# A change to a kernel

A Trainium2 kernel in Tile. Each change is traced through the code before it is run; then its result is given, and at the end why.

## The inputs

From the reference program:

~~~python
D_MODEL = 1024
BATCH = 1
SEQ = 1024
DEPTH = 1
CHUNK = 64
Q_BLOCK = 128
GLA_HEADS = 4
GLA_DK = 128
GLA_DV = 256
GLA_LOWRANK = 16
GLA_GATE_TEMP = 16.0
MLA_HEADS = 8
MLA_Q_LORA = 384
MLA_KV_LORA = 256
MLA_NOPE = 128
MLA_ROPE = 64
MLA_V = 128
ROPE_THETA = 10000.0
D_FF = ((8 * D_MODEL // 3 + 255) // 256) * 256
NORM_EPS = 1e-6
IN_SPLITS = (
    GLA_HEADS * GLA_DK,
    GLA_HEADS * GLA_DK,
    GLA_HEADS * GLA_DV,
    GLA_HEADS * GLA_DV,
    GLA_LOWRANK,
    MLA_Q_LORA,
    MLA_KV_LORA,
    MLA_ROPE,
)
D_IN = sum(IN_SPLITS)
GLA_WIDTH = GLA_HEADS * GLA_DV
MLA_WIDTH = MLA_HEADS * MLA_V
kernel_name = "hybrid_gla_mla_gated_sandwich_block"
_drawn_inputs = setup_inputs
def setup_inputs(seed: int = 0) -> dict:
    key = jax.random.key(seed)
    ks = jax.random.split(key, 24)
    f32 = jnp.float32
    def w(k, shape, fan_in):
        return jax.random.normal(k, shape, f32) * (fan_in ** -0.5)
    def gain(k, dim):
        return 1.0 + 0.02 * jax.random.normal(k, (DEPTH, dim), f32)
    x = jax.random.normal(ks[0], (BATCH, SEQ, D_MODEL), f32)
    offsets = jax.random.randint(ks[1], (BATCH, 1), 0, 4096, dtype=jnp.int32)
    positions = offsets + jnp.arange(SEQ, dtype=jnp.int32)[None, :]
    return {
        "x": x,
        "positions": positions,
        "pre_mix_norm": gain(ks[2], D_MODEL),
        "w_in": w(ks[3], (DEPTH, D_MODEL, D_IN), D_MODEL),
        "w_a2": w(ks[4], (DEPTH, GLA_LOWRANK, GLA_HEADS * GLA_DK), GLA_LOWRANK),
        "b_a2": 0.1 * jax.random.normal(ks[5], (DEPTH, GLA_HEADS * GLA_DK), f32),
        "gla_norm": gain(ks[6], GLA_DV),
        "w_o_gla": w(ks[7], (DEPTH, GLA_WIDTH, D_MODEL), GLA_WIDTH),
        "q_norm": gain(ks[8], MLA_Q_LORA),
        "w_uq": w(ks[9], (DEPTH, MLA_Q_LORA, MLA_HEADS * (MLA_NOPE + MLA_ROPE)), MLA_Q_LORA),
        "kv_norm": gain(ks[10], MLA_KV_LORA),
        "w_ukv": w(ks[11], (DEPTH, MLA_KV_LORA, MLA_HEADS * (MLA_NOPE + MLA_V)), MLA_KV_LORA),
        "w_o_mla": w(ks[12], (DEPTH, MLA_WIDTH, D_MODEL), MLA_WIDTH),
        "w_gate": w(ks[13], (DEPTH, D_MODEL, 2 * D_MODEL), D_MODEL),
        "b_gate": 0.02 * jax.random.normal(ks[14], (DEPTH, 2 * D_MODEL), f32),
        "w_out": w(ks[15], (DEPTH, D_MODEL, D_MODEL), D_MODEL),
        "post_mix_norm": gain(ks[16], D_MODEL),
        "pre_ffn_norm": gain(ks[17], D_MODEL),
        "w_ffn_gate": w(ks[18], (DEPTH, D_MODEL, D_FF), D_MODEL),
        "w_ffn_up": w(ks[19], (DEPTH, D_MODEL, D_FF), D_MODEL),
        "w_ffn_down": w(ks[20], (DEPTH, D_FF, D_MODEL), D_FF),
        "post_ffn_norm": gain(ks[21], D_MODEL),
    }
def setup_inputs(seed=0):
    import zlib
    import numpy as np
    out = dict(_drawn_inputs(seed))
    spreads = {}
    factors = {'gla_norm': 27.216,
     'q_norm': 8.0,
     'kv_norm': 8.0,
     'b_gate': 8.0,
     'post_mix_norm': 3.474,
     'pre_ffn_norm': 3.449,
     'post_ffn_norm': 16.398,
     'b_a2': 3.849}
    for name, (base, spread) in spreads.items():
        noise = np.random.default_rng([zlib.crc32(name.encode()), seed]).standard_normal(out[name].shape)
        drawn = base * np.exp(spread * noise) if base else spread * noise
        out[name] = __import__('jax').numpy.asarray(drawn.astype(out[name].dtype))
    for name, factor in factors.items():
        out[name] = (out[name] * factor).astype(out[name].dtype)
    return out
~~~

## The kernel

This version passes the check below. Parts that the changes do not touch are left out, as marked.

~~~python
import math
from contextlib import ExitStack
import concourse.bass as bass
import concourse.tile as tile
from concourse import mybir
F32 = mybir.dt.float32
F32R = mybir.dt.float32r
I32 = mybir.dt.int32
AF = mybir.ActivationFunctionType
ALU = mybir.AluOpType
AX = mybir.AxisListType
PSUM = bass.MemoryType.PSUM
DRAM = bass.MemoryType.DRAM
P = 128
D = 1024
KD = D // P
S = 1024
NT = S // P
H2 = 512
HEADS_A = 4
DV = 256
HEADS_B = 8
CQ = 3
CKV = 2
NOPE = 128
ROPE = 64
DFF = 2816
KF = DFF // P
EPS = 1e-6
MASKED = -3.0e38
INV_FREQ_BITS = [
# ... lines 32 to 36 left out
G_PRE, G_PM, G_PF, G_PO, G_Q, G_KV, G_GLA, G_BG, G_INV, G_ONE = 0, 8, 16, 24, 32, 35, 37, 39, 55, 56
G_N = 57
C_ID, C_ONES, C_REV, C_CH = 0, 128, 256, 384
C_N = 386
NU = 34
NH = 14
NRAW = 6
NW = 7
def body(tc, a, out):
    nc = tc.nc
    act, dve, pe, pool, dma = nc.scalar, nc.vector, nc.tensor, nc.gpsimd, nc.sync.dma_start
    ctx = ExitStack()
    cp = ctx.enter_context(tc.tile_pool(name="cp", bufs=1))
    sp = ctx.enter_context(tc.tile_pool(name="sp", bufs=1))
    pp = ctx.enter_context(tc.tile_pool(name="pp", bufs=1, space=PSUM))
    dp = ctx.enter_context(tc.tile_pool(name="dp", bufs=1, space=DRAM))
    cnt = [0]
    def nm(s):
        cnt[0] += 1
        return f"{s}_{cnt[0]}"
    def U(shape, dt=F32, name="u"):
        return sp.tile(shape, dt, tag="u", name=nm(name), bufs=NU)
    def Hf(name="h", dt=F32, shape=(P, H2)):
        return sp.tile(list(shape), dt, tag="h", name=nm(name), bufs=NH)
    def A(shape=(P, 2, H2), name="pA"):
        return pp.tile(list(shape), F32, tag="A", name=nm(name), bufs=2)
    def B(shape=(P, H2), name="pB"):
        return pp.tile(list(shape), F32, tag="B", name=nm(name), bufs=4)
    def tiny(n, name="ty"):
        return sp.tile([P, n], F32, tag="tiny", name=nm(name), bufs=16)
    def mm(o, l, r, start, stop, skip=False):
        pe.matmul(o, l, r, start=start, stop=stop, skip_group_check=skip)
    def mm3(o, l, r, first, last, skip=False):
        mm(o, l[0], r[0], first, False, skip)
        mm(o, l[0], r[1], False, False, skip)
        mm(o, l[1], r[0], False, last, skip)
    def split(src, h, l):
        act.copy(h, src)
        dve.tensor_tensor(l, src, h.bitcast(F32), op=ALU.subtract)
    def wraw(src):
        n = src.shape[-1]
        raw = sp.tile([P, H2], F32, tag="raw", name=nm("raw"), bufs=NRAW)[:, :n]
        dma(raw, src)
        return raw
    def wop(src):
        n = src.shape[-1]
        h = sp.tile([P, H2], F32R, tag="wh", name=nm("wh"), bufs=NW)[:, :n]
        l = sp.tile([P, H2], F32R, tag="wl", name=nm("wl"), bufs=NW)[:, :n]
        split(src, h, l)
        return h, l
    def wload(src, n=P):
        res = []
        w = src.shape[-1]
        for c in range(0, w, H2):
            e = min(w, c + H2)
            h, l = wop(wraw(src[:, c:e]))
            for k in range((e - c) // n):
                res.append((h[:, k * n:(k + 1) * n], l[:, k * n:(k + 1) * n]))
        return res
    def cols(t, sl):
        return t[0][:, sl], t[1][:, sl]
    def proj(o, w, acts, sl):
        for kt, t in enumerate(acts):
            mm3(o, w[kt], cols(t, sl), kt == 0, kt == len(acts) - 1)
    HS = [slice(0, 512), slice(512, 1024)]
    ALL = slice(0, H2)
    def run(gen, n=1):
        if gen is not None:
            for _ in range(n):
                if next(gen, None) is None:
                    return
    def finish(gen):
        for _ in gen:
            pass
    bg = []
    def back(n=1):
        while bg and n > 0:
            if next(bg[0], None) is None:
                bg.pop(0)
            else:
                n -= 1
    cst = cp.tile([P, C_N], F32, name="cst")
    gn = cp.tile([P, G_N], F32, name="gn")
# ... lines 120 to 122 left out
    mhalf = cp.tile([P, 1], F32, name="mhalf")
    pool.memset(mhalf, -0.5)
    def g(c):
        return gn[:, c:c + 1]
    def rpow(dst, src, n):
        pool.tensor_tensor(dst, src, mhalf.broadcast_to([P, n]), op=ALU.pow)
    def norm(sq, dim, want_tok=None):
        pst = B(name="p_nrm1")
        for j in range(4):
            mm(pst[:, 2 * j:2 * j + 2], sq[:, j * P:(j + 1) * P], ones[:, 0:2], True, True)
        v = tiny(4)
        dve.tensor_scalar(v, pst[:, 0:8:2], 1.0 / dim, EPS, op0=ALU.mult, op1=ALU.add)
        r = tiny(4) if want_tok is None else want_tok
        rpow(r, v, 4)
        dg = Hf("dg")
        for j in range(4):
            dve.tensor_scalar(dg[:, j * P:(j + 1) * P], ident, r[:, j:j + 1], None, op0=ALU.mult)
        pb = B(name="p_nrm2")
        mm(pb, ones, dg, True, True)
        rb = Hf("rb")
        act.copy(rb, pb)
        return rb
    csD = dp.tile([2, 32, 1024], F32, name="csD")
    cnD = dp.tile([5, P, 1024], F32, name="cnD")
    kpD = dp.tile([2, P, 1024], F32, name="kpD")
    ogD = dp.tile([8, P, 1024], F32, name="ogD")
    gaD = dp.tile([8, P, 1024], F32, name="gaD")
    maD = dp.tile([8, P, 1024], F32, name="maD")
    gbD = dp.tile([8, P, 1024], F32, name="gbD")
    omD = dp.tile([8, P, 1024], F32, name="omD")
    x1D = dp.tile([2, 8, P, H2], F32, name="x1D")
    fD = dp.tile([2, KF, P, H2], F32, name="fD")
    def rotary():
        R = lambda: Hf("rr", F32, (P, 256))
        pos = Hf("pos", I32, (P, 256))
        dma(pos, a["pos"])
        MAGIC = 1.5 * 2 ** 23
        TWO_PI = 2 * math.pi
        PI1 = math.floor(TWO_PI * 2 ** 12) / 2 ** 12
        PI2 = math.floor((TWO_PI - PI1) * 2 ** 28) / 2 ** 28
        PI3 = TWO_PI - PI1 - PI2
        def rnd(src, scale):
            t, o = R(), R()
            dve.tensor_scalar(t, src, scale, MAGIC, op0=ALU.mult, op1=ALU.add)
            dve.tensor_scalar(o, t, MAGIC, None, op0=ALU.subtract)
            return o
        def fma(n, c, add):
            o = R()
            dve.scalar_tensor_tensor(o, n, c, add, op0=ALU.mult, op1=ALU.add)
            return o
        def turns(m, step):
            c = (step / TWO_PI) % 1.0
            c = c - round(c)
            ch = round(c * 2 ** 12) / 2 ** 12
            f = R()
            dve.tensor_scalar(f, m, ch, None, op0=ALU.mult)
            r = rnd(f, 1.0)
            o = R()
            dve.tensor_tensor(o, f, r, op=ALU.subtract)
            return fma(m, c - ch, o)
        def wrap(v):
            n = rnd(v, 1.0 / TWO_PI)
            v = fma(n, -PI1, v)
            v = fma(n, -PI2, v)
            return fma(n, -PI3, v)
# ... lines 188 to 194 left out
        r1 = fma(m2, -2.0 ** 20, ang)
        t2 = turns(m2, 2.0 ** 20)
        yield 1
        m1 = rnd(r1, 2.0 ** -8)
        r0 = fma(m1, -2.0 ** 8, r1)
        t1 = turns(m1, 2.0 ** 8)
        yield 1
        tf = R()
        dve.tensor_tensor(tf, t2, t1, op=ALU.add)
        r0 = wrap(r0)
# ... lines 205 to 222 left out
    sq = U([P, 1024], name="sq")
    for kt in range(KD):
# ... lines 225 to 232 left out
        for t in range(NT):
            mm3(kout[t], (h[:, t * P:(t + 1) * P], l[:, t * P:(t + 1) * P]), wk, kt == 0, kt == KD - 1)
        if kt == 0:
            act.activation(sq, x, AF.Square)
        else:
            s2 = U([P, 1024], name="s2")
            act.activation(s2, x, AF.Square)
            dve.tensor_tensor(sq, sq, s2, op=ALU.add)
        xs.append(x)
        xg.append((h, l))
        if kt > 0:
            back()
    rtok = cp.tile([P, NT], F32, name="rtok")
    kF = [U([P, 2, H2], name="kF") for _ in range(4)]
    for t in range(4, 8):
        act.copy(kF[t // 2][:, t % 2], kps[t - 2])
    for t2 in range(2):
        act.copy(kF[t2], kps[t2])
    rb = [norm(sq[:, HS[j]], D, rtok[:, 4 * j:4 * j + 4]) for j in range(2)]
    wha = wload(a["wha"])
    hps = A(name="p_ha")
    for kt in range(KD):
        for j in range(2):
            mm3(hps[:, j], wha[kt], cols(xg[kt], HS[j]), kt == 0, kt == KD - 1)
    back(10)
    hn = []
    for kt in range(KD):
        t = xs[kt]
        for j in range(2):
            dve.scalar_tensor_tensor(t[:, HS[j]], t[:, HS[j]], g(G_PRE + kt), rb[j], op0=ALU.mult, op1=ALU.mult)
        h, l = U([P, 1024], F32R, "hnh"), U([P, 1024], F32R, "hnl")
        split(t, h, l)
        hn.append((h, l))
    haS = U([P, 1024], F32R, "haS")
    pool.memset(haS[0:64].bitcast(F32), 0.0)
    kraw = U([P, 1024], name="kraw")
    hat = U([P, 1024], name="hat")
    for j in range(2):
        dve.tensor_tensor(hat[64:128, HS[j]], hps[64:128, j], rb[j][64:128], op=ALU.mult)
        dve.tensor_tensor(kraw[0:64, HS[j]], hps[0:64, j], rb[j][0:64], op=ALU.mult)
    act.activation(haS[64:128], hat[64:128], AF.Identity, bias=gn[64:128, G_ONE:G_ONE + 1])
    haT = U([P, 1024], F32R, "haT")
    act.copy(haT[96:128], hat[96:128])
    dve.tensor_tensor(haS[96:128], hat[96:128], haT[96:128].bitcast(F32), op=ALU.subtract)
    wa = wop(wraw(a["wa"]))
    rev = cp.tile([P, P + 2], F32R, name="rev")
    act.copy(rev, cst[:, C_REV:C_REV + P + 2])
    dec = cp.tile([P, HEADS_A, NT, 2], F32, name="dec")
    decp = B((P, HEADS_A, NT, 2), "p_decp")
    def decays():
        tc.keep_in_program_order(act.preload_act_table_set("natural_log_exp_and_others"))
        for t in range(NT):
# ... lines 285 to 296 left out
            rv = B(name="p_rv")
            mm(rv, rev[:, :P], lh, True, False)
            mm(rv, rev[:, :P], ll, False, True)
            for hh in range(HEADS_A):
                csl = slice(hh * P, (hh + 1) * P)
                mm(decp[:, hh, t], lh[:, csl], rev[:, P:P + 2], True, False)
                mm(decp[:, hh, t], ll[:, csl], rev[:, P:P + 2], False, True)
            e = Hf("e")
            act.activation(e, rv, AF.Exp, scale=1.0 / 16.0)
            kf = kF[t // 2][:, t % 2]
            dve.scalar_tensor_tensor(kf, kf, rtok[:, t:t + 1], e, op0=ALU.mult, op1=ALU.mult)
            yield 1
        act.activation(dec, decp, AF.Exp, scale=1.0 / 16.0)
    craw = [U([P, 1024], name="craw") for _ in range(CQ + CKV)]
    csq = [U([P, 1024], name="csq") for _ in range(2)]
    def latent_tile(m):
        w = wload(a["wc"][m])
        ps = A(name="p_c")
        for j in range(2):
            proj(ps[:, j], w, hn, HS[j])
        latent_evict(m, ps)
    def latent_evict(m, ps):
        i = 0 if m < CQ else 1
        psf = ps.rearrange("p a b -> p (a b)")
        act.copy(craw[m], psf)
        if m in (0, CQ):
            act.activation(csq[i], psf, AF.Square)
        else:
            t = U([P, 1024], name="ct")
            act.activation(t, psf, AF.Square)
            dve.tensor_tensor(csq[i], csq[i], t, op=ALU.add)
    def latent_norm(i):
        m0, n, gcol = ((0, CQ, G_Q), (CQ, CKV, G_KV))[i]
        for j in range(2):
            rb = norm(csq[i][:, HS[j]], n * P)
            yield 1
            for m in range(n):
                t = craw[m0 + m][:, HS[j]]
                dve.scalar_tensor_tensor(t, t, g(gcol + m), rb, op0=ALU.mult, op1=ALU.mult)
            yield 1
        for m in range(n):
            dma(cnD[m0 + m], craw[m0 + m])
    dgen = decays()
    ws = [wload(a["wc"][m]) for m in range(2)]
    pss = [A(name="p_c") for _ in range(2)]
    for kt in range(KD):
        for m in range(2):
            for j in range(2):
                mm3(pss[m][:, j], ws[m][kt], cols(hn[kt], HS[j]), kt == 0, kt == KD - 1)
    run(dgen, 2)
    for m in range(2):
        latent_evict(m, pss[m])
        run(dgen, 2)
    for m in range(2, CQ + CKV):
        latent_tile(m)
        run(dgen, 4)
        if m == CQ - 1:
            bg.append(latent_norm(0))
        back(2)
    finish(dgen)
    bg.append(latent_norm(1))
    def rot_tables():
        c = U([P, 1024], name="cos")
        s = U([P, 1024], name="sin")
        for q in range(4):
            dma(c[32 * q:32 * q + 32], csD[0])
            dma(s[32 * q:32 * q + 32], csD[1])
        act.mul(s[0:64], s[0:64], -1.0)
        return c, s
    def rotary_key():
        for j in range(2):
# ... lines 368 to 383 left out
            for i, t in enumerate((kph, kpl)):
                for q in range(4):
                    src = slice(32 * (q // 2), 32 * (q // 2) + 32)
                    dma(kpD[i, 32 * q:32 * q + 32, HS[j]], t[src].bitcast(F32))
            yield 1
    bg.append(rotary_key())
    kdm = [[U([P, NT, P], F32R, "kdm") for _ in range(2)] for _ in range(2)]
    qm = [[U([P, NT, P], F32R, "qm") for _ in range(2)] for _ in range(2)]
# ... lines 392 to 396 left out
    QS = P ** -0.5
    def gla_gate(hd, gs):
        wg = [wload(a["wg"][2 * hd + j]) for j in range(2)]
        for hh in range(2):
            for j in range(2):
                pg = B(name="p_g")
                for kt in range(KD):
                    mm3(pg, wg[j][kt], cols(hn[kt], HS[hh]), kt == 0, kt == KD - 1)
                    if kt == 3:
                        yield 1
                act.activation(gs[j][:, HS[hh]], pg, AF.Silu)
                yield 1
    def gla_scan(hd, vh, gs, og):
        state = [None]
        oT = [None]
        o = {}
        def kvp(t):
            v = (vh[t // 4][0][:, t % 4], vh[t // 4][1][:, t % 4])
            kv = B((P, 2, DV), "p_kv")
            for e in range(2):
                mm3(kv[:, e], (kdm[e][0][:, t], kdm[e][1][:, t]), v, True, True)
            s2 = Hf("st", F32, (P, 2, DV))
            for e in range(2):
                if state[0] is None:
                    dve.tensor_copy(s2[:, e], kv[:, e])
                else:
                    dve.scalar_tensor_tensor(s2[:, e], state[0], dec[:, hd, t, e:e + 1], kv[:, e], op0=ALU.mult, op1=ALU.add)
                state[0] = s2[:, e]
# ... lines 425 to 444 left out
        def tr(t, osc):
            if t % 4 == 1:
                oT[0] = A(name="p_oT")
            for i in range(2):
                for j in range(2):
                    c0 = ((t - 1 + i) % 4) * P
                    pe.transpose(oT[0][:, j, c0:c0 + P], osc[:, i, j * P:(j + 1) * P], ident)
            if t % 4 == 3:
                hsl = HS[t // 4]
                for j in range(2):
                    dve.scalar_tensor_tensor(og[j][:, hsl], oT[0][:, j], g(G_GLA + j), gs[j][:, hsl], op0=ALU.mult, op1=ALU.mult)
        cur = kvp(0)
        yield 1
        todo = None
        for t in range(NT):
            nxt = kvp(t + 1) if t + 1 < NT else None
            r = out(t, *cur)
            yield 1
            if r is not None:
                if todo is not None:
                    tr(*todo)
                todo = (t, r)
            cur = nxt
        yield 1
        tr(*todo)
    for hd in range(HEADS_A):
        w = wload(a["wq"][hd])
        ps = A(name="p_q")
        for j in range(2):
            proj(ps[:, j], w, hn, HS[j])
            back()
        pv = ps.rearrange("p a (t e c) -> p (a t) e c", t=4, e=2)
        for e in range(2):
            csl = slice(64 * e, 64 * e + 64)
            act.activation(qm[e][0][:, :, csl], pv[:, :, e], AF.Copy, scale=QS)
            dve.scalar_tensor_tensor(qm[e][1][:, :, csl], pv[:, :, e], QS, qm[e][0][:, :, csl].bitcast(F32), op0=ALU.mult, op1=ALU.subtract)
        wv = wload(a["wv"][hd], DV)
        vh = [(U([P, 4, DV], F32R, "vh"), U([P, 4, DV], F32R, "vl")) for _ in range(2)]
        for t4 in range(2):
            ps = A((P, 4, DV), "p_v")
            for tt in range(4):
                t = t4 * 4 + tt
                for kt in range(KD):
                    mm3(ps[:, tt], cols(hn[kt], slice(t * P, (t + 1) * P)), wv[kt], kt == 0, kt == KD - 1)
                back()
            split(ps, vh[t4][0], vh[t4][1])
            e = t4
            rsl = slice(64 * e, 64 * e + 64)
            for t2 in range(4):
                tsl = slice(2 * t2, 2 * t2 + 2)
                split(kF[t2][rsl, :, hd * P:(hd + 1) * P], kdm[e][0][rsl, tsl], kdm[e][1][rsl, tsl])
        gs = [U([P, 1024], name="gs") for _ in range(2)]
        og = [U([P, 1024], name="og") for _ in range(2)]
        ggen = gla_gate(hd, gs)
        sgen = gla_scan(hd, vh, gs, og)
        for _ in sgen:
            run(ggen)
        finish(ggen)
        for j in range(2):
            dma(ogD[2 * hd + j], og[j])
    back(100)
    for m in range(16):
        w = wload(a["wgate"][m])
        t = U([P, 1024], name="gate")
        for j in range(2):
            ps = B(name="p_gate")
            proj(ps, w, hn, HS[j])
            act.activation(t[:, HS[j]], ps, AF.Sigmoid, bias=g(G_BG + m))
        dma(gaD[m] if m < 8 else gbD[m - 8], t)
    ogs = []
    for kt in range(8):
        t = U([P, 1024], name="ogf")
        dma(t, ogD[kt])
        h, l = U([P, 1024], F32R, "ogh"), U([P, 1024], F32R, "ogl")
        split(t, h, l)
        ogs.append((h, l))
    def gla_out():
        for m in range(8):
            w = wload(a["wog"][m])
            ga = U([P, 1024], name="ga")
            dma(ga, gaD[m])
            for j in range(2):
                ps = B(name="p_wog")
                proj(ps, w, ogs, HS[j])
                dve.tensor_tensor(ga[:, HS[j]], ps, ga[:, HS[j]], op=ALU.mult)
            dma(maD[m], ga)
            yield 1
# ... lines 532 to 546 left out
    ct, st = rot_tables()
    SC = (NOPE + ROPE) ** -0.5
# ... lines 549 to 552 left out
        q2 = [U([P, 1024], F32R, "qs") for _ in range(2)]
# ... lines 554 to 569 left out
        for hh in range(2):
# ... lines 571 to 575 left out
        for t2 in range(4):
# ... lines 577 to 584 left out
    def head_prep(hd):
        for name, d, c in (("wqn", qn, cn[:CQ]), ("wkn", kn, cn[CQ:])):
            w = wload(a[name][hd])
            t = (U([P, 1024], F32R, "qnh"), U([P, 1024], F32R, "qnl"))
            d[hd] = t
            for j in range(2):
                ps = B(name="p_" + name)
                proj(ps, w, c, HS[j])
                split(ps, t[0][:, HS[j]], t[1][:, HS[j]])
                yield 1
    def qk(hd, blk):
        prs = []
        for i in (2 * blk, 2 * blk + 1):
# ... lines 598 to 621 left out
        return prs
    def pt(blk, prs):
        res = []
        for jp in range(blk + 1):
# ... lines 626 to 636 left out
        return res
    def av(hd, blk, ptt):
        po = B((P, 256), "p_av")
        for j in range(2 * blk + 2):
# ... lines 641 to 654 left out
    def prep_all():
        yield from head_prep(1)
        for pr in range(1, HEADS_B // 2):
            yield from pair_prep(pr)
            yield from head_prep(2 * pr + 1)
# ... lines 660 to 668 left out
    pend = None
    for s, (hd, blk) in enumerate(steps):
# ... lines 671 to 683 left out
        pend = cur
# ... lines 685 to 687 left out
    for kt in range(8):
# ... lines 689 to 697 left out
    for m in range(8):
# ... lines 699 to 709 left out
        mp.append((h, l))
    def half_out(j, wname, acts, sl, nk, filler=None):
        raw = [U([P, 2, H2], name="raw") for _ in range(4)]
        sq = Hf("sq")
        for m in range(8):
            ps = B(name="p_" + wname)
            for k0 in range(0, nk, 4):
                k1 = min(nk, k0 + 4)
                w = wload(a[wname][m][:, k0 * P:k1 * P])
                for kt in range(k0, k1):
                    mm3(ps, w[kt - k0], cols(acts[kt], sl), kt == 0, kt == nk - 1)
            dst = raw[m // 2][:, m % 2]
            act.copy(dst, ps)
            if m == 0:
                act.activation(sq, ps, AF.Square)
            else:
                t = Hf()
                act.activation(t, ps, AF.Square)
                dve.tensor_tensor(sq, sq, t, op=ALU.add)
            if filler is not None:
                filler(m)
        return [raw[m // 2][:, m % 2] for m in range(8)], sq
    def load_x(j):
        t = [U([P, 2, H2], name="xr") for _ in range(4)]
        for m in range(8):
            dma(t[m // 2][:, m % 2], a["xT"][m][:, HS[j]])
        return [t[m // 2][:, m % 2] for m in range(8)]
    def pre_ffn(j, raw, sq, xr):
        rb = norm(sq, D)
        yield 1
        sq2 = Hf("sq")
        for m in range(8):
            dve.scalar_tensor_tensor(raw[m], raw[m], g(G_PM + m), rb, op0=ALU.mult, op1=ALU.mult)
            dve.tensor_tensor(raw[m], raw[m], xr[m], op=ALU.add)
            dma(x1D[j, m], raw[m])
            if m == 0:
                act.activation(sq2, raw[m], AF.Square)
            else:
                t = Hf()
                act.activation(t, raw[m], AF.Square)
                dve.tensor_tensor(sq2, sq2, t, op=ALU.add)
            if m % 2:
                yield 1
        rb = norm(sq2, D)
        yield 1
        for m in range(8):
            dve.scalar_tensor_tensor(raw[m], raw[m], g(G_PF + m), rb, op0=ALU.mult, op1=ALU.mult)
            if m % 4 == 3:
                yield 1
    def op4(srcs, name):
        res = []
        for s in srcs:
            hl = U([P, 2, H2], F32R, name)
            split(s, hl[:, 0], hl[:, 1])
            res.append((hl[:, 0], hl[:, 1]))
        return res
    x0 = load_x(0)
    r0, s0 = half_out(0, "wout", mp, HS[0], KD)
    b11, b21 = [], []
    def chain0():
        yield from pre_ffn(0, r0, s0, x0)
        for k in range(4):
            b11.extend(op4([r0[k]], "b11"))
        yield 1
        for k in range(4):
            b21.extend(op4([r0[4 + k]], "b21"))
        yield 1
    c0 = chain0()
    r1, s1 = half_out(1, "wout", mp, HS[1], KD, lambda m: run(c0, 2 if m >= 4 else 1))
    finish(c0)
    x1 = load_x(1)
    def ablk(wn, m):
        return [wraw(a[wn][m][:, i * H2:(i + 1) * H2]) for i in range(2)]
    def wk4(w):
        h, l = w
        return [(h[:, k * P:(k + 1) * P], l[:, k * P:(k + 1) * P]) for k in range(4)]
    def bprod(o, aop, bop, first=True):
        w = wk4(aop)
        for k in range(4):
            mm3(o, w[k], bop[k], first and k == 0, k == 3, not first)
    pre = {}
    NPRE = 3
    def prepass(mp_):
        u = U([P, 2, H2], name="pre")
        sg = Hf("sg")
        for i, wn in enumerate(("wfg", "wfu")):
            a11, a12 = ablk(wn, 2 * mp_)
            x = B(name="p_pre")
            bprod(x, wop(a11), b11)
            act.copy(u[:, i], x)
            bprod(x, wop(a12), b21, False)
            if i == 0:
                act.activation(sg, x, AF.Silu)
            else:
                dve.tensor_tensor(sg, x, sg, op=ALU.mult)
                dma(fD[0, 2 * mp_], sg)
            pre[(wn, mp_)] = u[:, i]
            yield 1
    c1 = pre_ffn(1, r1, s1, x1)
    run(c1)
    for mp_ in range(NPRE):
        for _ in prepass(mp_):
            run(c1, 2 if mp_ else 1)
    finish(c1)
    t1s, t2s, t3s, t4s, b22 = [], [], [], [], []
    for p in range(4):
        t3 = Hf("t3")
        dve.tensor_tensor(t3, r1[p + 4], r1[p], op=ALU.subtract)
        b22 += op4([r1[p + 4]], "b22")
        dve.tensor_tensor(r1[p], r1[p], r0[p], op=ALU.subtract)
        dve.tensor_tensor(r1[p + 4], r1[p + 4], r1[p], op=ALU.subtract)
        t2s += op4([r1[p + 4]], "T2")
        t3s += op4([t3], "T3")
        t1s += op4([r1[p]], "T1")
        dve.tensor_tensor(r0[p + 4], r0[p + 4], r1[p + 4], op=ALU.subtract)
        t4s += op4([r0[p + 4]], "T4")
    def wino(wn, mp_, parity):
        a11, a12 = ablk(wn, 2 * mp_)
        a21, a22 = ablk(wn, 2 * mp_ + 1)
        s1, s2, s3, s4 = Hf("s1"), Hf("s2"), Hf("s3"), Hf("s4")
        dve.tensor_tensor(s1, a21, a22, op=ALU.add)
        dve.tensor_tensor(s2, s1, a11, op=ALU.subtract)
        dve.tensor_tensor(s4, a12, s2, op=ALU.subtract)
        dve.tensor_tensor(s3, a11, a21, op=ALU.subtract)
        if parity:
            y, z, w, x = [B(name="p_wb") for _ in range(4)]
        else:
            q1, q2 = A(name="p_wa"), A(name="p_wa")
            y, z, w, x = q1[:, 0], q1[:, 1], q2[:, 0], q2[:, 1]
        if (wn, mp_) in pre:
            p1, c11 = pre.pop((wn, mp_)), None
        else:
            p1 = Hf("p1")
            bprod(x, wop(a11), b11)
            act.copy(p1, x)
            c11 = x
        u2, u3 = Hf("u2"), Hf("u3")
        bprod(y, wop(s2), t2s)
        dve.tensor_tensor(u2, y, p1, op=ALU.add)
        if c11 is x:
            bprod(x, wop(a12), b21, False)
        bprod(y, wop(s3), t3s, False)
        dve.tensor_tensor(u3, y, p1, op=ALU.add)
        bprod(z, wop(s1), t1s)
        c22 = Hf("c22")
        dve.tensor_tensor(c22, z, u3, op=ALU.add)
        bprod(w, wop(a22), t4s)
        dve.tensor_tensor(u3, w, u3, op=ALU.add)
        bprod(z, wop(s4), b22, False)
        dve.tensor_tensor(u2, z, u2, op=ALU.add)
        return (c11, u2, u3, c22)
    for mp_ in range(KF // 2):
        gts = wino("wfg", mp_, 0)
        gsl = []
        for c in gts:
            t = Hf("sg") if c is not None else None
            gsl.append(t)
            if c is not None:
                act.activation(t, c, AF.Silu)
        ups = wino("wfu", mp_, 1)
        for i, c in enumerate(ups):
            if c is None:
                continue
            dve.tensor_tensor(gsl[i], c, gsl[i], op=ALU.mult)
            dma(fD[i % 2, 2 * mp_ + i // 2], gsl[i])
    def load_f(j, m):
        t = Hf("fr")
        dma(t, fD[j, m])
        return op4([t], "f")[0]
    def last_norm(j, raw, sq):
        rb = norm(sq, D)
        yield 1
        for m in range(8):
            xr = Hf("xr")
            dma(xr, x1D[j, m])
            dve.scalar_tensor_tensor(raw[m], raw[m], g(G_PO + m), rb, op0=ALU.mult, op1=ALU.mult)
            dve.tensor_tensor(raw[m], raw[m], xr, op=ALU.add)
            dma(out[m][:, HS[j]], raw[m])
            yield 1
    f0 = [load_f(0, m) for m in range(KF)]
    f1 = []
    raw, sq = half_out(0, "wfd", f0, ALL, KF, lambda m: f1.extend(load_f(1, k) for k in (range(0, 8) if m == 6 else range(8, KF) if m == 7 else ())))
    ln0 = last_norm(0, raw, sq)
    raw, sq = half_out(1, "wfd", f1, ALL, KF, lambda m: run(ln0, 2))
    finish(ln0)
    finish(last_norm(1, raw, sq))
    ctx.close()
def _blocks(w, cols=128):
    import numpy as np
    k, m = w.shape
    return np.ascontiguousarray(w.reshape(k // 128, 128, m // cols, cols).transpose(2, 1, 0, 3).reshape(m // cols, 128, (k // 128) * cols))
def layout(inputs):
# ... lines 902 to 941 left out
    gn[:, G_INV] = np.tile(np.array(INV_FREQ_BITS, np.uint32).view(np.float32), 4)
# ... lines 943 to 952 left out
def kernel(**inputs):
# ... lines 954 to 958 left out
    for name, t in layout(inputs).items():
        arrays[f"in_{name}_dram"] = t
        aps[name] = nc.dram_tensor(f"in_{name}_dram", t.shape, mybir.dt.from_np(t.dtype), kind="ExternalInput").ap()
    out = nc.dram_tensor("out_0_dram", (8, 128, 1024), F32, kind="ExternalOutput").ap()
# ... lines 963 to 968 left out
~~~

## The check

Each version is built for the chip and then run in the instruction-level simulator with its race detector on. The run must end, and the outputs must be finite and agree with the reference within bounds. A version can fail by a data race, a semaphore race, a deadlock, NaN or inf, wrong values, a read of memory that it has not written, or a refusal by the build. The simulator fills memory that was never written with NaN and refuses most reads of bytes that still belong to an earlier tile. Tile gives a tile its slot at its first write; tiles of one tag take their slots in the order in which the code first writes them, while other ready work may be reordered; a deadlock over slots is found when the kernel is built.

## Change 1, to the kernel above

~~~diff
--- before.py
+++ after.py
@@ -42,6 +42,7 @@
 NH = 14
 NRAW = 6
 NW = 7
+NPRE = 12
 def body(tc, a, out):
     nc = tc.nc
     act, dve, pe, pool, dma = nc.scalar, nc.vector, nc.tensor, nc.gpsimd, nc.sync.dma_start
@@ -126,7 +127,7 @@
         return gn[:, c:c + 1]
     def rpow(dst, src, n):
         pool.tensor_tensor(dst, src, mhalf.broadcast_to([P, n]), op=ALU.pow)
-    def norm(sq, dim, want_tok=None):
+    def norm(sq, dim, box, want_tok=None):
         pst = B(name="p_nrm1")
         for j in range(4):
             mm(pst[:, 2 * j:2 * j + 2], sq[:, j * P:(j + 1) * P], ones[:, 0:2], True, True)
@@ -137,11 +138,12 @@
         dg = Hf("dg")
         for j in range(4):
             dve.tensor_scalar(dg[:, j * P:(j + 1) * P], ident, r[:, j:j + 1], None, op0=ALU.mult)
+        yield 1
         pb = B(name="p_nrm2")
         mm(pb, ones, dg, True, True)
         rb = Hf("rb")
         act.copy(rb, pb)
-        return rb
+        box.append(rb)
     csD = dp.tile([2, 32, 1024], F32, name="csD")
     cnD = dp.tile([5, P, 1024], F32, name="cnD")
     kpD = dp.tile([2, P, 1024], F32, name="kpD")
@@ -151,6 +153,8 @@
     gbD = dp.tile([8, P, 1024], F32, name="gbD")
     omD = dp.tile([8, P, 1024], F32, name="omD")
     x1D = dp.tile([2, 8, P, H2], F32, name="x1D")
+    p1D = dp.tile([2, 16, P, H2], F32, name="p1D")
+    hnD = dp.tile([8, P, 1024], F32, name="hnD")
     fD = dp.tile([2, KF, P, H2], F32, name="fD")
     def rotary():
         R = lambda: Hf("rr", F32, (P, 256))
@@ -248,12 +252,19 @@
         act.copy(kF[t // 2][:, t % 2], kps[t - 2])
     for t2 in range(2):
         act.copy(kF[t2], kps[t2])
-    rb = [norm(sq[:, HS[j]], D, rtok[:, 4 * j:4 * j + 4]) for j in range(2)]
+    rb = []
+    nrm = [norm(sq[:, HS[j]], D, rb, rtok[:, 4 * j:4 * j + 4]) for j in range(2)]
     wha = wload(a["wha"])
     hps = A(name="p_ha")
     for kt in range(KD):
         for j in range(2):
             mm3(hps[:, j], wha[kt], cols(xg[kt], HS[j]), kt == 0, kt == KD - 1)
+        if kt == 0:
+            run(nrm[0])
+            run(nrm[1])
+        elif kt == 2:
+            run(nrm[0])
+            run(nrm[1])
     back(10)
     hn = []
     for kt in range(KD):
@@ -262,6 +273,7 @@
             dve.scalar_tensor_tensor(t[:, HS[j]], t[:, HS[j]], g(G_PRE + kt), rb[j], op0=ALU.mult, op1=ALU.mult)
         h, l = U([P, 1024], F32R, "hnh"), U([P, 1024], F32R, "hnl")
         split(t, h, l)
+        dma(hnD[kt], t)
         hn.append((h, l))
     haS = U([P, 1024], F32R, "haS")
     pool.memset(haS[0:64].bitcast(F32), 0.0)
@@ -328,8 +340,9 @@
     def latent_norm(i):
         m0, n, gcol = ((0, CQ, G_Q), (CQ, CKV, G_KV))[i]
         for j in range(2):
-            rb = norm(csq[i][:, HS[j]], n * P)
-            yield 1
+            box = []
+            yield from norm(csq[i][:, HS[j]], n * P, box)
+            rb = box[0]
             for m in range(n):
                 t = craw[m0 + m][:, HS[j]]
                 dve.scalar_tensor_tensor(t, t, g(gcol + m), rb, op0=ALU.mult, op1=ALU.mult)
@@ -503,14 +516,153 @@
         for j in range(2):
             dma(ogD[2 * hd + j], og[j])
     back(100)
-    for m in range(16):
-        w = wload(a["wgate"][m])
-        t = U([P, 1024], name="gate")
-        for j in range(2):
-            ps = B(name="p_gate")
-            proj(ps, w, hn, HS[j])
-            act.activation(t[:, HS[j]], ps, AF.Sigmoid, bias=g(G_BG + m))
-        dma(gaD[m] if m < 8 else gbD[m - 8], t)
+    def op4(srcs, name):
+        res = []
+        for s in srcs:
+            hl = U([P, 2, H2], F32R, name)
+            split(s, hl[:, 0], hl[:, 1])
+            res.append((hl[:, 0], hl[:, 1]))
+        return res
+    def bprod(o, w, bop, first=True):
+        h, l = w
+        for k in range(4):
+            ksl = slice(k * P, (k + 1) * P)
+            mm3(o, (h[:, ksl], l[:, ksl]), bop[k], first and k == 0, k == 3, not first)
+    def wino(ops, slot, groups, npre, between, step=1):
+        n = [0]
+        kept = {}
+        def prep(gi):
+            wn, m0, m1, use = groups[gi]
+            r = [[wraw(a[wn][m][:, i * H2:(i + 1) * H2]) for i in range(2)] for m in (m0, m1)]
+            sa, sb = U([P, 2, H2], name="sa"), U([P, 2, H2], name="sb")
+            d = dict(a11=r[0][0], a12=r[0][1], a22=r[1][1], s1=sa[:, 0], s2=sa[:, 1], s3=sb[:, 0], s4=sb[:, 1])
+            if gi < npre:
+                kept[gi] = Hf("p1")
+                dma(kept[gi], p1D[slot, gi])
+            dve.tensor_tensor(d["s1"], r[1][0], r[1][1], op=ALU.add)
+            dve.tensor_tensor(d["s2"], d["s1"], r[0][0], op=ALU.subtract)
+            dve.tensor_tensor(d["s3"], r[0][0], r[1][0], op=ALU.subtract)
+            dve.tensor_tensor(d["s4"], r[0][1], d["s2"], op=ALU.subtract)
+            return d
+        pend = []
+        def flush(depth):
+            while len(pend) > depth:
+                w, f = pend.pop(0)
+                f(w)
+        def task(src, f):
+            pend.append((wop(src), f))
+            flush(2)
+        def early(gi):
+            wn, m0, m1, use = groups[gi]
+            r = [wraw(a[wn][m0][:, i * H2:(i + 1) * H2]) for i in range(2)]
+            st = {}
+            def f1(w):
+                st["x"] = B(name="p_pre")
+                bprod(st["x"], w, ops["b11"])
+                p1 = Hf("p1")
+                act.copy(p1, st["x"])
+                dma(p1D[slot, gi], p1)
+            def f2(w):
+                bprod(st["x"], w, ops["b21"], False)
+                use(0, st["x"])
+            task(r[0], f1)
+            between()
+            task(r[1], f2)
+            between()
+        def full(gi, d, nxt):
+            use = groups[gi][3]
+            st = {}
+            def banks():
+                if gi % 2:
+                    st["y"], st["z"], st["w"], st["x"] = [B(name="p_wb") for _ in range(4)]
+                else:
+                    q1, q2 = A(name="p_wa"), A(name="p_wa")
+                    st["y"], st["z"], st["w"], st["x"] = q1[:, 0], q1[:, 1], q2[:, 0], q2[:, 1]
+            def f1(w):
+                banks()
+                bprod(st["x"], w, ops["b11"])
+                st["p1"] = Hf("p1")
+                act.copy(st["p1"], st["x"])
+            def f6(w):
+                if gi < npre:
+                    banks()
+                    st["p1"] = kept.pop(gi)
+                st["u2"], st["u3"] = Hf("u2"), Hf("u3")
+                bprod(st["y"], w, ops["t2"])
+                dve.tensor_tensor(st["u2"], st["y"], st["p1"], op=ALU.add)
+            def f2(w):
+                bprod(st["x"], w, ops["b21"], False)
+                use(0, st["x"])
+            def f7(w):
+                bprod(st["y"], w, ops["t3"], False)
+                dve.tensor_tensor(st["u3"], st["y"], st["p1"], op=ALU.add)
+            def f5(w):
+                bprod(st["z"], w, ops["t1"])
+                c = Hf("c22")
+                dve.tensor_tensor(c, st["z"], st["u3"], op=ALU.add)
+                use(3, c)
+            def f4(w):
+                bprod(st["w"], w, ops["t4"])
+                dve.tensor_tensor(st["u3"], st["w"], st["u3"], op=ALU.add)
+                use(2, st["u3"])
+            def f3(w):
+                bprod(st["z"], w, ops["b22"], False)
+                dve.tensor_tensor(st["u2"], st["z"], st["u2"], op=ALU.add)
+                use(1, st["u2"])
+            res = None
+            if gi >= npre:
+                task(d["a11"], f1)
+            task(d["s2"], f6)
+            if gi >= npre:
+                task(d["a12"], f2)
+            task(d["s3"], f7)
+            task(d["s1"], f5)
+            if nxt is not None:
+                res = prep(nxt)
+            task(d["a22"], f4)
+            task(d["s4"], f3)
+            return res
+        for gi in range(npre):
+            early(gi)
+        flush(0)
+        between(True)
+        d = prep(0)
+        for gi in range(len(groups)):
+            d = full(gi, d, gi + 1 if gi + 1 < len(groups) else None)
+        flush(0)
+    def t_ops(ops, b11, b12, b21, b22):
+        t3 = Hf("t3")
+        dve.tensor_tensor(t3, b22, b12, op=ALU.subtract)
+        ops["b22"] += op4([b22], "b22")
+        dve.tensor_tensor(b12, b12, b11, op=ALU.subtract)
+        dve.tensor_tensor(b22, b22, b12, op=ALU.subtract)
+        ops["t2"] += op4([b22], "t2")
+        ops["t3"] += op4([t3], "t3")
+        ops["t1"] += op4([b12], "t1")
+        dve.tensor_tensor(b21, b21, b22, op=ALU.subtract)
+        ops["t4"] += op4([b21], "t4")
+    hops = dict(b11=[cols(hn[p], HS[0]) for p in range(4)], b21=[cols(hn[p + 4], HS[0]) for p in range(4)],
+                b22=[], t1=[], t2=[], t3=[], t4=[])
+    def gate_ops():
+        for p in range(4):
+            blk = []
+            for q, j in ((p, 0), (p, 1), (p + 4, 0), (p + 4, 1)):
+                t = Hf("hb")
+                dma(t, hnD[q][:, HS[j]])
+                blk.append(t)
+            yield 1
+            t_ops(hops, *blk)
+            yield 1
+    ggen = gate_ops()
+    def gate_use(m0, m1):
+        def use(i, src):
+            m = (m0, m1)[i // 2]
+            t = Hf("gate")
+            act.activation(t, src, AF.Sigmoid, bias=g(G_BG + m))
+            dma((gaD[m] if m < 8 else gbD[m - 8])[:, HS[i % 2]], t)
+        return use
+    wino(hops, 0, [("wgate", m, m + 1, gate_use(m, m + 1)) for m in range(0, 16, 2)], 4,
+         lambda end=False: finish(ggen) if end else run(ggen))
     ogs = []
     for kt in range(8):
         t = U([P, 1024], name="ogf")
@@ -735,8 +887,9 @@
             dma(t[m // 2][:, m % 2], a["xT"][m][:, HS[j]])
         return [t[m // 2][:, m % 2] for m in range(8)]
     def pre_ffn(j, raw, sq, xr):
-        rb = norm(sq, D)
-        yield 1
+        box = []
+        yield from norm(sq, D, box)
+        rb = box[0]
         sq2 = Hf("sq")
         for m in range(8):
             dve.scalar_tensor_tensor(raw[m], raw[m], g(G_PM + m), rb, op0=ALU.mult, op1=ALU.mult)
@@ -750,19 +903,13 @@
                 dve.tensor_tensor(sq2, sq2, t, op=ALU.add)
             if m % 2:
                 yield 1
-        rb = norm(sq2, D)
-        yield 1
+        box = []
+        yield from norm(sq2, D, box)
+        rb = box[0]
         for m in range(8):
             dve.scalar_tensor_tensor(raw[m], raw[m], g(G_PF + m), rb, op0=ALU.mult, op1=ALU.mult)
             if m % 4 == 3:
                 yield 1
-    def op4(srcs, name):
-        res = []
-        for s in srcs:
-            hl = U([P, 2, H2], F32R, name)
-            split(s, hl[:, 0], hl[:, 1])
-            res.append((hl[:, 0], hl[:, 1]))
-        return res
     x0 = load_x(0)
     r0, s0 = half_out(0, "wout", mp, HS[0], KD)
     b11, b21 = [], []
@@ -778,107 +925,40 @@
     r1, s1 = half_out(1, "wout", mp, HS[1], KD, lambda m: run(c0, 2 if m >= 4 else 1))
     finish(c0)
     x1 = load_x(1)
-    def ablk(wn, m):
-        return [wraw(a[wn][m][:, i * H2:(i + 1) * H2]) for i in range(2)]
-    def wk4(w):
-        h, l = w
-        return [(h[:, k * P:(k + 1) * P], l[:, k * P:(k + 1) * P]) for k in range(4)]
-    def bprod(o, aop, bop, first=True):
-        w = wk4(aop)
-        for k in range(4):
-            mm3(o, w[k], bop[k], first and k == 0, k == 3, not first)
-    pre = {}
-    NPRE = 3
-    def prepass(mp_):
-        u = U([P, 2, H2], name="pre")
-        sg = Hf("sg")
-        for i, wn in enumerate(("wfg", "wfu")):
-            a11, a12 = ablk(wn, 2 * mp_)
-            x = B(name="p_pre")
-            bprod(x, wop(a11), b11)
-            act.copy(u[:, i], x)
-            bprod(x, wop(a12), b21, False)
-            if i == 0:
-                act.activation(sg, x, AF.Silu)
-            else:
-                dve.tensor_tensor(sg, x, sg, op=ALU.mult)
-                dma(fD[0, 2 * mp_], sg)
-            pre[(wn, mp_)] = u[:, i]
-            yield 1
-    c1 = pre_ffn(1, r1, s1, x1)
-    run(c1)
-    for mp_ in range(NPRE):
-        for _ in prepass(mp_):
-            run(c1, 2 if mp_ else 1)
-    finish(c1)
-    t1s, t2s, t3s, t4s, b22 = [], [], [], [], []
-    for p in range(4):
-        t3 = Hf("t3")
-        dve.tensor_tensor(t3, r1[p + 4], r1[p], op=ALU.subtract)
-        b22 += op4([r1[p + 4]], "b22")
-        dve.tensor_tensor(r1[p], r1[p], r0[p], op=ALU.subtract)
-        dve.tensor_tensor(r1[p + 4], r1[p + 4], r1[p], op=ALU.subtract)
-        t2s += op4([r1[p + 4]], "T2")
-        t3s += op4([t3], "T3")
-        t1s += op4([r1[p]], "T1")
-        dve.tensor_tensor(r0[p + 4], r0[p + 4], r1[p + 4], op=ALU.subtract)
-        t4s += op4([r0[p + 4]], "T4")
-    def wino(wn, mp_, parity):
-        a11, a12 = ablk(wn, 2 * mp_)
-        a21, a22 = ablk(wn, 2 * mp_ + 1)
-        s1, s2, s3, s4 = Hf("s1"), Hf("s2"), Hf("s3"), Hf("s4")
-        dve.tensor_tensor(s1, a21, a22, op=ALU.add)
-        dve.tensor_tensor(s2, s1, a11, op=ALU.subtract)
-        dve.tensor_tensor(s4, a12, s2, op=ALU.subtract)
-        dve.tensor_tensor(s3, a11, a21, op=ALU.subtract)
-        if parity:
-            y, z, w, x = [B(name="p_wb") for _ in range(4)]
-        else:
-            q1, q2 = A(name="p_wa"), A(name="p_wa")
-            y, z, w, x = q1[:, 0], q1[:, 1], q2[:, 0], q2[:, 1]
-        if (wn, mp_) in pre:
-            p1, c11 = pre.pop((wn, mp_)), None
-        else:
-            p1 = Hf("p1")
-            bprod(x, wop(a11), b11)
-            act.copy(p1, x)
-            c11 = x
-        u2, u3 = Hf("u2"), Hf("u3")
-        bprod(y, wop(s2), t2s)
-        dve.tensor_tensor(u2, y, p1, op=ALU.add)
-        if c11 is x:
-            bprod(x, wop(a12), b21, False)
-        bprod(y, wop(s3), t3s, False)
-        dve.tensor_tensor(u3, y, p1, op=ALU.add)
-        bprod(z, wop(s1), t1s)
-        c22 = Hf("c22")
-        dve.tensor_tensor(c22, z, u3, op=ALU.add)
-        bprod(w, wop(a22), t4s)
-        dve.tensor_tensor(u3, w, u3, op=ALU.add)
-        bprod(z, wop(s4), b22, False)
-        dve.tensor_tensor(u2, z, u2, op=ALU.add)
-        return (c11, u2, u3, c22)
+    fops = dict(b11=b11, b21=b21, b22=[], t1=[], t2=[], t3=[], t4=[])
+    def ffn_ops():
+        yield from pre_ffn(1, r1, s1, x1)
+        for p in range(4):
+            t_ops(fops, r0[p], r1[p], r0[p + 4], r1[p + 4])
+            yield 1
+    fgen = ffn_ops()
+    sg = {}
+    def gate_of(mp_):
+        def use(i, src):
+            t = Hf("sg")
+            act.activation(t, src, AF.Silu)
+            sg[mp_, i] = t
+        return use
+    def up_of(mp_):
+        def use(i, src):
+            t = sg.pop((mp_, i))
+            dve.tensor_tensor(t, src, t, op=ALU.mult)
+            dma(fD[i % 2, 2 * mp_ + i // 2], t)
+        return use
+    fgroups = []
     for mp_ in range(KF // 2):
-        gts = wino("wfg", mp_, 0)
-        gsl = []
-        for c in gts:
-            t = Hf("sg") if c is not None else None
-            gsl.append(t)
-            if c is not None:
-                act.activation(t, c, AF.Silu)
-        ups = wino("wfu", mp_, 1)
-        for i, c in enumerate(ups):
-            if c is None:
-                continue
-            dve.tensor_tensor(gsl[i], c, gsl[i], op=ALU.mult)
-            dma(fD[i % 2, 2 * mp_ + i // 2], gsl[i])
+        fgroups.append(("wfg", 2 * mp_, 2 * mp_ + 1, gate_of(mp_)))
+        fgroups.append(("wfu", 2 * mp_, 2 * mp_ + 1, up_of(mp_)))
+    run(fgen)
+    wino(fops, 1, fgroups, NPRE, lambda end=False: finish(fgen) if end else run(fgen))
     def load_f(j, m):
         t = Hf("fr")
         dma(t, fD[j, m])
         return op4([t], "f")[0]
     def last_norm(j, raw, sq):
-        rb = norm(sq, D)
-        yield 1
+        box = []
+        yield from norm(sq, D, box)
+        rb = box[0]
         for m in range(8):
             xr = Hf("xr")
             dma(xr, x1D[j, m])
~~~

### Trace

1. Hunks in order.
 - `NPRE = 12` becomes a module constant.
 - `norm` becomes a generator with a `box` and a yield between its halves. It touches tags B, tiny and h.
 - DRAM tiles `p1D` [2,16,P,H2] and `hnD` [8,P,1024] are added.
 - The first norms are interleaved with the `hps` products.
 - `dma(hnD[kt], t)` is added to the `hn` loop.
 - `latent_norm`, `pre_ffn` and `last_norm` use `yield from norm`.
 - The 16-block gate loop is replaced by a generic `wino` (8 groups, npre 4) with `op4`, `bprod`, `t_ops`, `gate_ops` and `gate_use`. It touches tags u, h, raw, wh, wl, A and B.
 - The FFN's `prepass` and old `wino` are replaced by `fops`, `ffn_ops` and `wino(fops, 1, fgroups, NPRE, ...)`.

2. Norm interleave. Is `rb` filled before it is read, and in the right order? At kt 0, `run(nrm[0])` and `run(nrm[1])` each advance to the `yield 1`. At kt 2 each ends and appends, first j=0 and then j=1. `rb[j]` is first read in the `hn` loop, after kt 7. `rtok` is written by `rpow` in the first half. This closes on `elif kt == 2`.

3. `yield from norm(...)` elsewhere. The generator's end appends `rb`, then `rb = box[0]` is read. In `pre_ffn` the `box = []` is fresh for the second norm. The number of yields per norm stays one. Closed.

4. `hnD`. `dma(hnD[kt], t)` follows the two `scalar_tensor_tensor` writes of `t`, so it stores the scaled float32 activations. `gate_ops` loads `hnD[q][:, HS[j]]` for q = p and p+4, so all eight rows are written before they are read. DRAM tiles are tracked by Tile, so the load waits for the store. Closed.

5. `p1D`. `early(gi)` stores gi = 0..3 in slot 0 and 0..11 in slot 1, against 16 rows. `prep(gi)` loads only `if gi < npre`, and every `prep` follows the `flush(0)` after the early loop. Each row is written before its load. Closed.

6. Algebra in `t_ops`. With b11, b12, b21, b22: t3 = b22 - b12; b12 becomes b12 - b11 (t1); b22 becomes b22 - b12 + b11 (t2); b21 becomes b21 - t2 (t4). In the removed FFN code r0[p], r1[p], r0[p+4], r1[p+4] take the same four roles with the same signs, so the values match. The original b22 is split into its own tile before the overwrite. In `full`, y gets s2·t2 then adds s3·t3, z gets s1·t1 then s4·b22, and w gets a22·t4, as before. No value fault is seen.

7. PSUM in `full`. For gi < npre, x is never written, so it takes no B slot. In the A form, `q2[:, 0]` is still used by w. x and w are separate 2 KiB halves of a two-bank tile, so the flag-clearing start of one matmul does not reach the other: the Trainium skill's PSUM page limits that clear to the bank containing the output. y's second product runs with `first` False, so it adds onto the first. Closed.

8. Tag h in the gate phase. `gate_ops` holds four `hb` plus one `t3`; the pending tasks add a `p1` and a `gate`. In the full phase there are at most two `kept`, then `p1`, `u2`, `u3`, `c22` and a gate tile. All are below 14. Closed.

9. Tag u in the gate phase. How many slots are live together against `NU = 34`? Each of eight kt makes `h, l = U([P, 1024], F32R, "hnh"), U([P, 1024], F32R, "hnl")`, so `hn` holds 16 tiles. `hops` takes `b11=[cols(hn[p], HS[0]) ...]` and `b21=[cols(hn[p + 4], HS[0]) ...]`, which are views of all sixteen, not copies. Each `op4` takes one more `U([P, 2, H2], F32R, name)`. `t_ops` calls it five times (b22, t2, t3, t1, t4) per p, so p = 0..3 makes 20 tiles. The sum is 16 + 20 = 36, before `sa` and `sb`.

10. Can any `hn` tile be released before the twentieth T tile? With npre = 4 and eight groups, gi = 4..7 run `task(d["a11"], f1)` with `bprod(st["x"], w, ops["b11"])` and `task(d["a12"], f2)` with `ops["b21"]`. Over k = 0..3 these read hn[0..3] and hn[4..7], high and low parts. They come after `between(True)`, which is `finish(ggen)`, so all twenty T tiles precede them in code. The sixteen stay held through gi = 7.

11. Can a T tile be released? Every T list is read by the full groups gi = 0..7, all after `between(True)`. None is released during `gate_ops`.

12. Count by hand. After p = 0: 16 + 5 = 21. After p = 1: 26. After p = 2: 31. At p = 3: b22 makes 32, t2 makes 33, t3 makes 34, and t1 needs a 35th. `gs`, `og`, `vh` and other u tiles can only add to the count.

13. Could reordering save it by running gi = 4..7's `hn` readers first? A-tag tiles are first written in code order: gi = 4's A tiles follow gi = 0's and gi = 2's. gi = 0's y needs `s2` in `sa`, a u tile ordered after the blocked t1 tile, so it cannot be written. In tag B, gi = 5's x likewise follows gi = 1's y, which needs a later u tile. The last `hn` readers are therefore behind the tile that waits for them. The cycle closes on every schedule.

14. The old gate loop held 16 `hn` tiles plus a rotating `gate`, so it fitted. The old FFN kept b11 and b21 packed as one tile per kt (8 rather than 16), so 8 + 20 = 28 fitted.

15. FFN, briefly. At p = 3's t1 the count is 8 + 19, plus r1's two tiles and one of r0, giving 30; later 28 + 2·2 = 32 with two `sa`/`sb` pairs. This fits. `sg` holds four tiles of tag h per mp_ plus temporaries. No further fault is seen.

16. Weighing. The new values, DRAM spills and PSUM halves hold up under the trace. The u tag needs 36 slots where 34 exist, with packed T tiles beside unpacked `hn` tiles. That is certain on every schedule and met while slots are assigned at build. The forecast is a deadlock over slots, at p = 3's `t1` tile or earlier.

Verdict before the run: it deadlocks (chance of passing: 4 in 100).

### Result

The version deadlocked.

~~~text
DeadlockException: Deadlock detected!
Tile raw_772_4357 (needed by I-4358, InstDMACopy from kernel.py::80) is waiting for a slot of tag 'raw' of pool 'sp' (bufs=6); all of that tag's slots are held by raw_753_4308, raw_754_4310, raw_755_4312, raw_756_4314, raw_770_4353, raw_771_4355.
Tile t1_748_4270 (needed by I-4271, InstTensorCopy from kernel.py::75) is waiting for a slot of tag 'u' of pool 'sp' (bufs=34); all of that tag's slots are held by b22_688_4046, b22_707_4117, b22_726_4188, b22_745_4259, hnh_120_589, hnh_122_596, hnh_124_603, hnh_126_610, hnh_128_617, hnh_130_624, hnh_132_631, hnh_134_638, hnl_121_590, hnl_123_597, hnl_125_604, hnl_127_611, hnl_129_618, hnl_131_625, hnl_133_632, hnl_135_639, t1_691_4057, t1_710_4128, t1_729_4199, t2_689_4051, t2_708_4122, t2_727_4193, t2_746_4264, t3_690_4054, t3_709_4125, t3_728_4196, t3_747_4267, t4_692_4061, t4_711_4132, t4_ [cut]
If the tiles on a line above must be live at the same time, raise bufs= for their tag or give some of them another tag.
  line 1043, in kernel: with tile.TileContext(nc) as tc:
~~~

## Trying a fix

Steps 9, 10 and 12 found it. The wanted `t1_748_4270` is p = 3's t1; its `u` line, cut inside the t4 names, shows 16 hnh/hnl and 15 T tiles, the missing three likely t4. `raw_772_4357` waits behind blocked `sa`. Packed HS[0] operands must let `hn` go.

~~~diff
--- before.py
+++ after.py
@@ -642,6 +642,9 @@
         dve.tensor_tensor(b21, b21, b22, op=ALU.subtract)
         ops["t4"] += op4([b21], "t4")
-    hops = dict(b11=[cols(hn[p], HS[0]) for p in range(4)], b21=[cols(hn[p + 4], HS[0]) for p in range(4)],
-                b22=[], t1=[], t2=[], t3=[], t4=[])
+    hops = dict(b11=[], b21=[], b22=[], t1=[], t2=[], t3=[], t4=[])
+    for q in range(8):
+        t = Hf("hb")
+        dma(t, hnD[q][:, HS[0]])
+        hops["b11" if q < 4 else "b21"] += op4([t], "hb")
     def gate_ops():
         for p in range(4):
~~~

The eight packed tiles carry the same splits of the same stored values, and no gate product reads `hn` any more. While `hn` is held the two sets make 24 tiles; afterwards 8 + 20 make 28, and two `sa`/`sb` pairs make 32 of 34. Each extra `hb` load leaves tag h after its split. The FFN's `wino` peaks at 32 by the same count. The residual risk is a fault in the later phases that the deadlock hid, or one resting on left-out lines. Chance of passing: 85 in 100.

The patched version passed the check.

The run confirms that the build now orders everything and the values pass; the patched version was not run on a chip. It cures the fault, adding no ordering of its own. It gives up using the resident `hn` splits: the HS[0] halves are loaded from `hnD` and split again, and `gate_ops` loads them once more. For "15 T tiles, the missing three likely t4": 17 are printed in full, two of them t4, and one holder is missing.

## Why change 1 failed

The deciding rule is that a tag's slots go to its tiles at first write, in code order, and a slot is free again only after its tile's last access, here a read. The check's text gives the first write and the code order. The message shows the other half: all sixteen `hn` tiles, which gi = 4..7 still read, are among the holders. The capacity is `NU = 34`. A view of half the columns holds the whole tile. Before the change the gate loop needed no T tiles beside `hn`, only a rotating `gate` tile, so no T tiles had to fit next to the sixteen.

On a chip. The build stops while the instructions are being ordered, so no program exists and nothing reaches a chip.

The trace in hindsight. The forecast was right. Steps 9 to 13 decided it. One false step, 14: "8 + 20 = 28 fitted" leaves out the three `pre` tiles of the removed FFN, which stay live until `pre.pop`; 8 + 20 + 3 = 31, and at p = 3's `t1` about 8 + 19 + 3 + 3 = 33 with the three raw tiles. It still fits, so the verdict is untouched. Step 15's finding that the FFN fits is supported by the patched version passing, since the patch leaves the FFN's lines as the change wrote them.

To carry over. When a change keeps operands alive for a new blocked product, count every tile of the tag that a later group still reads, and count a tile as wholly held when only half its columns are viewed. Compare that sum with the tag's `bufs` before looking at values.
